# A change to a kernel

A Trainium2 kernel in Tile. Each change is traced through the code before it is run; then its result is given, and at the end why.

## The inputs

From the reference program:

~~~python
D_MODEL = 1024
BATCH = 1
SEQ = 1024
DEPTH = 2
D_MIX = 2 * D_MODEL
EPS = 1e-6
A_WIDTH = D_MIX // 2
A_HEAD_DIM = 64
A_Q_HEADS = A_WIDTH // A_HEAD_DIM
A_KV_HEADS = 4
A_GROUP = A_Q_HEADS // A_KV_HEADS
A_KV_WIDTH = A_KV_HEADS * A_HEAD_DIM
WINDOW = 128
A_BLOCK = 128
B_WIDTH = D_MIX // 4
B_HEADS = 4
B_DK = B_WIDTH // (2 * B_HEADS)
B_DV = B_WIDTH // B_HEADS
B_QK_WIDTH = B_HEADS * B_DK
B_GATE_RANK = 16
B_GATE_TAU = 16.0
B_CHUNK = 16
C_WIDTH = D_MIX // 4
C_GROUP_CH = 16
C_GROUPS = C_WIDTH // C_GROUP_CH
C_STATE = 64
PROJ_SIZES = (A_WIDTH, A_KV_WIDTH, A_KV_WIDTH, A_WIDTH,
              B_QK_WIDTH, B_QK_WIDTH, B_WIDTH, B_GATE_RANK, B_WIDTH,
              C_WIDTH, C_WIDTH)
PROJ_COLS = sum(PROJ_SIZES)
kernel_name = "hybrid_swa_gla_s5_parallel_heads"
_drawn_inputs = setup_inputs
def setup_inputs(seed: int = 0) -> dict:
    key = jax.random.key(seed)
    ks = jax.random.split(key, 24)
    L, D = DEPTH, D_MODEL
    nrm = lambda k, shape, s: jax.random.normal(k, shape, jnp.float32) * s
    n_idx = jnp.arange(C_STATE, dtype=jnp.float32)
    return {
        "x": nrm(ks[0], (BATCH, SEQ, D), 1.0),
        "c": nrm(ks[1], (BATCH, D), 1.0),
        "w_mod": nrm(ks[2], (L, D, 3 * D), D ** -0.5),
        "b_mod": nrm(ks[3], (L, 3 * D), 0.02),
        "g_pre": 1.0 + nrm(ks[4], (L, D), 0.02),
        "g_post": 1.0 + nrm(ks[5], (L, D), 0.02),
        "w_in": nrm(ks[6], (L, D, PROJ_COLS), D ** -0.5),
        "attn_sinks": nrm(ks[7], (L, A_Q_HEADS), 0.5),
        "gla_w_alpha": nrm(ks[8], (L, B_GATE_RANK, B_QK_WIDTH), B_GATE_RANK ** -0.5),
        "gla_b_alpha": nrm(ks[9], (L, B_QK_WIDTH), 0.1),
        "gla_norm_g": 1.0 + nrm(ks[10], (L, B_WIDTH), 0.02),
        "s5_a_re": -0.5 + nrm(ks[11], (L, C_GROUPS, C_STATE), 0.01),
        "s5_a_im": math.pi * n_idx + nrm(ks[12], (L, C_GROUPS, C_STATE), 0.01),
        "s5_log_dt": jax.random.uniform(ks[13], (L, C_GROUPS), jnp.float32, math.log(1e-3), math.log(1e-1)),
        "s5_b_re": nrm(ks[14], (L, C_GROUPS, C_STATE, C_GROUP_CH), (2 * C_GROUP_CH) ** -0.5),
        "s5_b_im": nrm(ks[15], (L, C_GROUPS, C_STATE, C_GROUP_CH), (2 * C_GROUP_CH) ** -0.5),
        "s5_c_re": nrm(ks[16], (L, C_GROUPS, C_GROUP_CH, C_STATE), (2 * C_STATE) ** -0.5),
        "s5_c_im": nrm(ks[17], (L, C_GROUPS, C_GROUP_CH, C_STATE), (2 * C_STATE) ** -0.5),
        "s5_d": nrm(ks[18], (L, C_WIDTH), 1.0),
        "s5_w_glu": nrm(ks[19], (L, C_WIDTH, C_WIDTH), C_WIDTH ** -0.5),
        "s5_b_glu": nrm(ks[20], (L, C_WIDTH), 0.02),
        "w_out": nrm(ks[21], (L, D_MIX, D), D_MIX ** -0.5),
    }
def setup_inputs(seed=0):
    import zlib
    import numpy as np
    out = dict(_drawn_inputs(seed))
    spreads = {}
    factors = {'g_post': 3.472,
     'gla_norm_g': 6.077,
     's5_a_re': 64.0,
     's5_log_dt': 30.672,
     's5_b_re': 31.8,
     's5_b_im': 31.048,
     's5_c_re': 30.648,
     's5_c_im': 29.6,
     's5_b_glu': 64.0,
     'attn_sinks': 6.368,
     's5_a_im': 8.0}
    for name, (base, spread) in spreads.items():
        noise = np.random.default_rng([zlib.crc32(name.encode()), seed]).standard_normal(out[name].shape)
        drawn = base * np.exp(spread * noise) if base else spread * noise
        out[name] = __import__('jax').numpy.asarray(drawn.astype(out[name].dtype))
    for name, factor in factors.items():
        out[name] = (out[name] * factor).astype(out[name].dtype)
    return out
~~~

## The kernel

This version passes the check below. Parts that the changes do not touch are left out, as marked.

~~~python
import math
from collections import deque
from contextlib import ExitStack
import numpy as np
import concourse.bass as bass
import concourse.tile as tile
from concourse import mybir
from concourse.masks import make_identity
from concourse._compat import with_exitstack
F32 = mybir.dt.float32
F32R = mybir.dt.float32r
BF16 = mybir.dt.bfloat16
U8 = mybir.dt.uint8
I32 = mybir.dt.int32
AF = mybir.ActivationFunctionType
ALU = mybir.AluOpType
AX = mybir.AxisListType
PSUM = bass.MemoryType.PSUM
DRAM = bass.MemoryType.DRAM
P = 128
D = 1024
S = 1024
DEPTH = 2
NT = S // P
KD = D // P
EPS = 1e-6
OFF_AQ, OFF_AK, OFF_AV, OFF_AG = 0, 1024, 1280, 1536
OFF_BQ, OFF_BK, OFF_BV, OFF_BLR, OFF_BG = 2560, 2816, 3072, 3584, 3600
OFF_CU, OFF_CG = 4112, 4624
MIX_A = (0, 1, 2, 3, 4, 5, 13, 15)
MIX_B = (8, 9, 10, 11)
MIX_C = (12, 6, 14, 7)
class Trunk:
    def __init__(self, ctx, tc, ins, out, dbg=None):
        self.ctx, self.tc, self.nc = ctx, tc, tc.nc
        self.i = ins
        self.out = out
        self.dbg = dbg or {}
    def split(self, hi, lo, src):
        self.nc.scalar.copy(hi, src)
        self.nc.vector.tensor_tensor(out=lo, in0=src, in1=hi.bitcast(F32), op=ALU.subtract)
    def setup(self):
        nc, tc, ctx = self.nc, self.tc, self.ctx
        self.cp = ctx.enter_context(tc.tile_pool(name="const", bufs=1))
        self.big = ctx.enter_context(tc.tile_pool(name="big", bufs=1))
        self.wp = ctx.enter_context(tc.tile_pool(name="wp", bufs=1))
        self.lp = ctx.enter_context(tc.tile_pool(name="lp", bufs=2))
        self.dp = ctx.enter_context(tc.tile_pool(name="dp", bufs=1, space=DRAM))
        self.ps = ctx.enter_context(tc.tile_pool(name="ps", bufs=8, space=PSUM))
        self.Hr = self.big.tile([P, 16, S], F32R, name="H")
        self.M = self.big.tile([P, 16, S], F32, name="M")
        self.ident = self.cp.tile([P, P], F32, name="ident")
        make_identity(nc, self.ident)
        self.ones = self.cp.tile([P, P], F32, name="ones")
        nc.vector.memset(self.ones, 1.0)
        self.nhalf = self.cp.tile([P, 16], F32, name="nhalf")
        nc.vector.memset(self.nhalf, -0.5)
        self.vraw = self.M[:, 14:16, :].rearrange("p a b -> p (a b)").rearrange("p (g t n) -> p g t n", g=4, t=NT)
        self.xmid = self.dp.tile([S, D], F32, name="xmid")
        self.ggd = [self.dp.tile([1, D], F32, name=f"gg{l}") for l in range(DEPTH)]
        self.ss = [self.cp.tile([P, 2, KD], F32, name=f"ss{l}") for l in range(DEPTH)]
        self.q, self.credit = deque(), 0.0
    def pool(self, name, bufs=2):
        return self.tc.tile_pool(name=name, bufs=bufs, reuse_waits="tile")
    def psum(self, name="ps"):
        tag, bufs = ("pj", 2) if name == "pj" else ("ps", 6)
        return self.ps.tile([P, 512], F32, tag=tag, name=name, bufs=bufs)
    def queue(self, name, gen, units=4):
        self.q.append([name, gen, units, units > 0])
    def prefetch(self, n=0):
        if len(self.q) > n and self.q[n][3]:
            next(self.q[n][1])
            self.q[n][3] = False
    def unit(self):
        while self.q:
            self.prefetch()
            if next(self.q[0][1], "end") != "end":
                self.q[0][2] -= 1
                if self.q[0][2] <= 2:
                    self.prefetch(1)
                return True
            self.q.popleft()
        return False
    def pump(self, n):
        self.credit += n
        while self.credit >= 1:
            if not self.unit():
                self.credit = 0.0
                return
            self.credit -= 1
    def finish(self, name=None):
        while self.q and (name is None or any(e[0] == name for e in self.q)):
            self.unit()
    def drive(self, main, rate=1.0):
        for n in main:
            self.pump(rate * (1 if n is None else n))
    def rstd(self, ss, n, w=1):
        nc = self.nc
        nc.gpsimd.tensor_scalar(out=ss, in0=ss, scalar1=1.0 / n, scalar2=EPS, op0=ALU.mult, op1=ALU.add)
        nc.gpsimd.tensor_tensor(out=ss, in0=ss, in1=self.nhalf[:, :w], op=ALU.pow)
    def mod_add(self, acc, w, k):
        if k == 0:
            self.nc.vector.tensor_scalar_mul(acc, w, self.cc[:, 0:1])
        else:
            self.nc.vector.scalar_tensor_tensor(out=acc, in0=w, scalar=self.cc[:, k:k + 1], in1=acc,
                                                op0=ALU.mult, op1=ALU.add)
    def mod_cols(self, l, j, accs):
        nc = self.nc
        bm = self.lp.tile([P, KD], F32, name="bm")
# ... lines 110 to 113 left out
        dst = self.ss[l][:, j, :]
        nc.vector.tensor_tensor(out=dst, in0=pm[:, 0:KD], in1=bm, op=ALU.add)
        if j:
            gp = self.lp.tile([P, KD], F32, name="gp")
            nc.sync.dma_start(gp, self.i["g_pre"][l].rearrange("(k p) -> p k", p=P))
            nc.vector.scalar_tensor_tensor(out=dst, in0=dst, scalar=1.0, in1=gp, op0=ALU.add, op1=ALU.mult)
    def mod_part(self, l, j):
# ... lines 121 to 128 left out
        if j < 4:
            bm = self.lp.tile([P, KD], F32, name="bm")
# ... lines 131 to 136 left out
            if j >= 2:
                gp = self.lp.tile([P, KD], F32, name="gp")
# ... lines 139 to 155 left out
    def startup(self):
        nc, i, M = self.nc, self.i, self.M
        self.cc = self.cp.tile([P, KD], F32, name="cc")
        nc.sync.dma_start(self.cc, i["c"].rearrange("o (k p) -> p (o k)", p=P))
        nc.scalar.activation(self.cc, self.cc, AF.Silu)
        def xtile(t):
            x = stage[t]
            ss = self.lp.tile([P, 1], F32, name="ss1", bufs=3)
# ... lines 164 to 177 left out
        def use(n):
            if n < NT:
                return xtile(n)
            k, j = n % KD, 2 - n // KD
            self.mod_add(acc[j], stage[n], k)
            if k == KD - 1:
                self.mod_cols(0, j, lambda k: acc[j][:, k * P:(k + 1) * P])
        acc = [M[:, 14, :], M[:, 15, :]]
        stage = [M[:, 8 + n, :] for n in range(6)]
        stage += [self.sp.tile([P, D], F32, name="stage", bufs=6) for _ in range(6)]
# ... lines 188 to 203 left out
        for sl in (slice(0, 256), slice(256, 512), slice(512, 1024)):
# ... lines 205 to 209 left out
    def prenorm(self, l, x_sb, xn, t):
        nc = self.nc
        shift, gs = self.ss[l][:, 0, :], self.ss[l][:, 1, :]
        junk = self.sp.tile([P, D], BF16, name="junk", tag="junk", bufs=1)
        ss = self.lp.tile([P, 1], F32, name="ss1", bufs=3)
        nc.scalar.activation(junk, x_sb, AF.Square, accum_out=ss)
# ... lines 216 to 218 left out
        v = self.sp.tile([P, KD, P], F32, name="hv", bufs=2)
# ... lines 220 to 234 left out
        sl = slice(t * P, (t + 1) * P)
        self.split(self.Hr[:, 0:KD, sl], self.Hr[:, KD:2 * KD, sl], v)
        yield
    def wraw(self):
        return self.wp.tile([P, 544], F32, name="wraw", tag="wraw", bufs=3)
    def wsplit(self, shape, srcs):
        nc = self.nc
        raw = self.wraw()
        hi = self.wp.tile([P, 544], F32R, name="whi", tag="whi", bufs=4)
        lo = self.wp.tile([P, 544], F32R, name="wlo", tag="wlo", bufs=4)
# ... lines 245 to 259 left out
        for half in range(2):
# ... lines 261 to 272 left out
    def proj_tok(self, l, cols, sink):
        nc = self.nc
        N = sum(n for _, n in cols)
# ... lines 276 to 289 left out
    def attn_consts(self):
        nc = self.nc
        dist = self.cp.tile([P, 2 * P], F32, name="dist")
        nc.gpsimd.iota(dist, pattern=[[-1, 2 * P]], base=P, channel_multiplier=1,
                       allow_small_or_imprecise_dtypes=True)
        nc.gpsimd.affine_select(out=dist, in_=dist, pattern=[[-1, 2 * P]], compare_op=ALU.is_ge,
                                fill=1e34, base=P, channel_multiplier=1)
        nc.gpsimd.affine_select(out=dist, in_=dist, pattern=[[1, 2 * P]], compare_op=ALU.is_ge,
                                fill=1e34, base=-1, channel_multiplier=-1)
        self.dist = dist
        self.slopes = np.exp2(-8.0 * np.arange(1, 17, dtype=np.float32) / np.float32(16)).astype(np.float32)
    def attn_layer(self, l):
        nc = self.nc
        self.sink = self.lp.tile([P, 16], F32, name="sink")
        nc.sync.dma_start(self.sink, self.i["attn_sinks"][l:l + 1, :].to_broadcast([P, 16]))
        nc.gpsimd.tensor_scalar(out=self.sink, in0=self.sink, scalar1=-1.0, scalar2=1.0, op0=ALU.mult, op1=ALU.mult)
        self.kd = self.ap.tile([P, 2, S], F32R, name="kd", bufs=1)
        self.vg = self.ap.tile([P, NT, P], F32R, name="vg", bufs=1)
    def proj_av(self, l):
        nc = self.nc
        self.lr = self.lp.tile([P, NT, 16], F32, name="lr", bufs=1)
        def sink(pj, t):
            nc.scalar.mul(self.vraw[:, :, t, :], pj[:, 0:256].rearrange("p (g n) -> p g n", g=4), 0.5)
            nc.vector.tensor_copy(self.lr[:, t, :], pj[:, 256:272])
        return self.proj_tok(l, [(OFF_AV, 256), (OFF_BLR, 16)], sink)
    def proj_ak(self, l, pair):
        return self.proj_T(l, OFF_AK + pair * P,
                           lambda pj, half, ts_: self.nc.scalar.copy(self.M[:, 12 + pair, ts_], pj))
    def keys(self, g, half):
        nc = self.nc
        sl = slice(half * 512, (half + 1) * 512)
        src = self.M[64 * (g % 2):64 * (g % 2) + 64, 12 + g // 2, sl]
        for e in range(2):
            ps_ = slice(64 * e, 64 * e + 64)
            nc.scalar.copy(self.kd[ps_, 0, sl], src)
            nc.vector.tensor_tensor(out=self.kd[ps_, 1, sl], in0=src, in1=self.kd[ps_, 0, sl].bitcast(F32),
                                    op=ALU.subtract)
    def values(self, g, half):
        ts_ = slice(half * 4, half * 4 + 4)
        self.split(self.vg[:, ts_, 0:64], self.vg[:, ts_, 64:128], self.vraw[:, g, ts_, :])
    def w2(self, name):
        return self.ap.tile([P, 512], F32, name=name, tag="w2", bufs=4)
    def proj_aq(self, l, pair):
        nc = self.nc
        qs = self.qs[pair] = [self.ap.tile([P, 2, 512], F32R, name="qs", bufs=3) for _ in range(2)]
        def sink(pj, half, ts_):
            q = qs[half]
            for h in range(2):
                src = pj[64 * h:64 * h + 64, :]
                nc.scalar.mul(q[0:64, h, :], src, 0.125)
                nc.vector.scalar_tensor_tensor(out=q[64:128, h, :], in0=src, scalar=0.125,
                                               in1=q[0:64, h, :].bitcast(F32),
                                               op0=ALU.mult, op1=ALU.subtract)
        return self.proj_T(l, OFF_AQ + pair * P, sink)
    def advance(self, flight, gen=None):
        if gen is not None:
            flight.append(gen)
        for f in list(flight):
            if next(f, "end") == "end":
                flight.remove(f)
    def attention(self, l, side):
# ... lines 351 to 363 left out
        def enqueue(name):
            if name == "glu":
                self.queue(name, self.s5_glu(l), 0)
            else:
                self.queue(name, make[name[0]](l, int(name[1:])))
        def step(gen):
            if next(gen, "end") != "end":
                flight.append(gen)
        for name in ("q0", "g0", "g1"):
            enqueue(name)
        for half in range(2):
            self.keys(0, half)
            self.values(0, half)
        for pair in range(8):
# ... lines 378 to 382 left out
            bias = self.ap.tile([P, 2, 2 * P], F32, name="bias")
# ... lines 384 to 420 left out
        for _ in side:
            pass
        self.finish()
    def attn_block(self, pair, b, qs, bias):
# ... lines 425 to 427 left out
        k0 = max(b - 1, 0) * P
        n = 2 * P if b else P
        o0 = 2 * P - n
        p = self.ap.tile([P, 2, 2 * P + 1], F32, name="p", bufs=3)
# ... lines 432 to 438 left out
        st = self.ap.tile([P, 4], F32, name="st", bufs=4)
# ... lines 440 to 449 left out
        dg = self.ap.tile([P, 2, P], F32, name="dg", bufs=2)
# ... lines 451 to 454 left out
        pt = self.psum("pT")
        for kt in range(nk):
# ... lines 457 to 459 left out
        ph = self.ap.tile([P, 512], F32R, name="ph", bufs=1)
        pl = self.ap.tile([P, 512], F32R, name="pl", bufs=1)
        self.split(ph[:, 0:nk * 256], pl[:, 0:nk * 256], pt[:, 0:nk * 256])
        yield
        po = self.psum("po")
        for kt in range(nk):
# ... lines 466 to 469 left out
        t2 = self.ap.tile([64, 256], F32, name="t2", bufs=1)
        nc.scalar.copy(t2, po[64:128, 0:256])
        m = self.M[:, MIX_A[pair], b * P:(b + 1) * P]
        o = self.ap.tile([P, P], F32, name="o") if pair < 6 else m
# ... lines 474 to 476 left out
        if pair < 6:
            nc.gpsimd.tensor_tensor(out=m, in0=m, in1=o, op=ALU.mult)
    def gla_consts(self):
        nc = self.nc
        self.lmask = []
        with self.pool("gm") as gp:
            for e in range(7):
                L = 1 << e
                nb = P // (2 * L)
                m = gp.tile([P, nb, L], F32, name="gm")
                nc.gpsimd.memset(m, 1.0)
                nc.gpsimd.affine_select(out=m, in_=m, pattern=[[-2 * L, nb], [0, L]], compare_op=ALU.is_ge,
                                        fill=0.0, base=0, channel_multiplier=1)
                nc.gpsimd.affine_select(out=m, in_=m, pattern=[[2 * L, nb], [0, L]], compare_op=ALU.is_ge,
                                        fill=0.0, base=L - 1, channel_multiplier=-1)
                mu = self.cp.tile([P, nb, L], U8, name=f"lmask{e}")
                nc.gpsimd.tensor_copy(mu, m)
                self.lmask.append(mu)
    def proj_bqk(self, l, j):
        nc = self.nc
        def sink(pj, half, ts_):
            if j < 2:
                nc.scalar.mul(self.M[:, j, ts_], pj, 0.125)
            else:
                nc.scalar.copy(self.M[:, j, ts_], pj)
        return self.proj_T(l, (OFF_BQ if j < 2 else OFF_BK) + (j % 2) * P, sink)
    def proj_bv(self, l, j):
        self.vb = self.M[:, 4:8, :].rearrange("p a b -> p (a b)").rearrange("p (t n) -> p t n", t=NT)
        return self.proj_tok(l, [(OFF_BV + j * 256, 256)], lambda pj, t: self.nc.scalar.copy(
            self.vb[:, t, j * 256:(j + 1) * 256], pj[:, :256]))
    def gla(self, l):
        nc = self.nc
        i = self.i
        wa = self.lp.tile([16, 256], F32, name="wa", bufs=1)
        nc.sync.dma_start(wa, i["gla_w_alpha"][l])
        ba = self.lp.tile([P, 2], F32, name="ba", bufs=1)
        nc.sync.dma_start(ba, i["gla_b_alpha"][l].rearrange("(j p) -> p j", p=P))
        gn = self.lp.tile([P, 4], F32, name="gn", bufs=1)
        nc.sync.dma_start(gn, i["gla_norm_g"][l].rearrange("(j p) -> p j", p=P))
        nc.gpsimd.tensor_scalar(out=gn, in0=gn, scalar1=0.5, scalar2=1.0, op0=ALU.mult, op1=ALU.mult)
        self.gst = {}
        lrT = self.x4("lrT")[0:16, :]
        for h in range(2):
            pl = self.psum("plr")
            for j in range(4):
                nc.tensor.transpose(pl[0:16, j * P:(j + 1) * P], self.lr[:, h * 4 + j, :], self.ident)
            nc.vector.tensor_copy(lrT[:, h * 512:(h + 1) * 512], pl[0:16, :])
        bc = []
        for pr in range(2):
            bc.append((yield from self.gla_decay(pr, wa, ba, lrT)))
        A = [self.gla_a(pr) for pr in range(2)]
        items = [self.gla_states(pr, bc[pr]) for pr in range(2)]
        items += [self.gla_level(pr, e, bc[pr], A[pr]) for e in range(6, -1, -1) for pr in range(2)]
        yield from self.gla_diag(0, A[0])
        yield from self.gla_diag(1, A[1])
        flight = deque()
        while items or flight:
            if items:
                f = items.pop(0)
                next(f)
                flight.append(f)
            if len(flight) > 1 or not items:
                f = flight.popleft()
                if next(f, "end") != "end":
                    flight.appendleft(f)
            yield
        self.finish()
        prev = None
        for pr in range(2):
            for q in range(4):
                f = self.gla_out(pr, q, A[pr], *self.gst[pr], gn)
                next(f)
                yield
                if prev is not None:
                    for _ in prev:
                        pass
                prev = f
            if pr == 0:
                self.queue("k0", self.proj_ak(l, 0))
        for _ in prev:
            pass
    def x4(self, name):
        return self.gp.tile([P, S], F32, tag="X", name=name, bufs=5)
    def gla_decay(self, pr, wa, ba, lrT):
        nc = self.nc
        bc = self.gp.tile([P, S], F32, name="bc", bufs=2)
        for h in range(2):
            ts_ = slice(h * 512, (h + 1) * 512)
            pz = self.psum("pz")
            nc.tensor.matmul(pz, wa[:, pr * P:(pr + 1) * P], lrT[:, ts_], start=True, stop=True)
            ze = self.x4("ze")
            z, e = ze[:, 0:512], ze[:, 512:1024]
            nc.scalar.activation(z, pz, AF.Identity, bias=ba[:, pr:pr + 1])
            nc.vector.scalar_tensor_tensor(out=e, in0=z, scalar=-1.0, in1=z, op0=ALU.mult, op1=ALU.min)
            nc.scalar.activation(e, e, AF.Exp)
            nc.scalar.activation(e, e, AF.Ln, bias=1.0)
            nc.vector.scalar_tensor_tensor(out=e, in0=z, scalar=0.0, in1=e, op0=ALU.min, op1=ALU.subtract)
            for c in range(4):
                cs = slice(h * 512 + c * P, h * 512 + (c + 1) * P)
                nc.vector.tensor_tensor_scan(out=bc[:, cs], data0=self.ones, data1=e[:, c * P:(c + 1) * P],
                                             initial=0.0, op0=ALU.mult, op1=ALU.add)
            yield
        return bc
    def gla_states(self, pr, bc):
        nc, gp = self.nc, self.gp
        qT, kT = self.M[:, pr, :], self.M[:, 2 + pr, :]
        bc3 = bc.rearrange("p (c t) -> p c t", t=P)
        kt = self.x4("kt")
        kt3 = kt.rearrange("p (c t) -> p c t", t=P)
        nc.gpsimd.tensor_tensor(out=kt3, in0=bc3[:, :, P - 1:P].to_broadcast([P, NT, P]), in1=bc3, op=ALU.subtract)
        nc.scalar.activation(kt, kt, AF.Exp, scale=1.0 / 16)
        nc.vector.tensor_tensor(out=kt, in0=kt, in1=kT, op=ALU.mult)
        dec = gp.tile([P, NT], F32, name="dec", bufs=2)
        nc.scalar.activation(dec, bc3[:, :, P - 1], AF.Exp, scale=1.0 / 16)
        yield
        ktok = self.x4("ktok").rearrange("p (c t) -> p c t", t=P)
        for h in range(2):
            pk = self.psum("pk")
            for j in range(4):
                c = h * 4 + j
                nc.tensor.transpose(pk[:, j * P:(j + 1) * P], kt[:, c * P:(c + 1) * P], self.ident)
            nc.scalar.copy(ktok[:, h * 4:h * 4 + 4, :], pk.rearrange("p (c t) -> p c t", t=P))
        yield
        st = gp.tile([P, NT, P], F32, name="st", bufs=2)
        for h in range(2):
            pu = self.psum("pu")
            for j in range(4):
                c = h * 4 + j
                if c == NT - 1:
                    continue
                for e in range(2):
                    nc.tensor.matmul(pu[64 * e:64 * e + 64, j * P:(j + 1) * P], ktok[:, c, 64 * e:64 * e + 64],
                                     self.vb[:, c, (2 * pr + e) * P:(2 * pr + e + 1) * P], start=True, stop=True)
            for j in range(4):
                c = h * 4 + j
                if c == NT - 1:
                    continue
                if c == 0:
                    nc.vector.tensor_copy(st[:, 1, :], pu[:, 0:P])
                else:
                    nc.vector.scalar_tensor_tensor(out=st[:, c + 1, :], in0=st[:, c, :], scalar=dec[:, c:c + 1],
                                                   in1=pu[:, j * P:(j + 1) * P], op0=ALU.mult, op1=ALU.add)
            yield
        self.gst[pr] = st, bc
    def gla_a(self, pr):
        if pr == 0:
            return self.M[:, 12:14, :].rearrange("p a b -> p (a b)").rearrange("p (a t) -> p a t", t=P)
        return self.gp.tile([P, 16, P], F32, name="A", bufs=1)
    def gla_diag(self, pr, A):
        nc = self.nc
        qT, kT = self.M[:, pr, :], self.M[:, 2 + pr, :]
        idb = self.ident.unsqueeze(1).to_broadcast([P, 4, P])
        for q in range(4):
            pa = self.psum("pa")
            for j in range(4):
                e, c = divmod(q * 4 + j, NT)
                cs = slice(c * P, (c + 1) * P)
                nc.tensor.matmul(pa[:, j * P:(j + 1) * P], kT[64 * e:64 * e + 64, cs], qT[64 * e:64 * e + 64, cs],
                                 start=True, stop=True)
            nc.vector.tensor_tensor(out=A[:, q * 4:q * 4 + 4, :], in0=pa.rearrange("p (a t) -> p a t", t=P),
                                    in1=idb, op=ALU.mult)
            if q % 2:
                yield
    def gla_level(self, pr, e_, bc, A):
        nc = self.nc
        qT, kT = self.M[:, pr, :], self.M[:, 2 + pr, :]
        L = 1 << e_
        nb = P // (2 * L)
        X = self.x4("X")
        v = lambda T: T.rearrange("p (b h t) -> p b h t", h=2, t=L)
        Xv, Bv, qv, kv = v(X), v(bc), v(qT), v(kT)
        ref = Bv[:, :, 0, L - 1:L].to_broadcast([P, S // (2 * L), L])
        nc.gpsimd.tensor_tensor(out=Xv[:, :, 0, :], in0=ref, in1=Bv[:, :, 0, :], op=ALU.subtract)
        nc.gpsimd.tensor_tensor(out=Xv[:, :, 1, :], in0=Bv[:, :, 1, :], in1=ref, op=ALU.subtract)
        nc.scalar.activation(X, X, AF.Exp, scale=1.0 / 16)
        nc.vector.tensor_tensor(out=Xv[:, :, 0, :], in0=Xv[:, :, 0, :], in1=kv[:, :, 0, :], op=ALU.mult)
        nc.vector.tensor_tensor(out=Xv[:, :, 1, :], in0=Xv[:, :, 1, :], in1=qv[:, :, 1, :], op=ALU.mult)
        if e_ == 0:
            nc.scalar.activation(bc, bc, AF.Exp, scale=1.0 / 16)
            nc.gpsimd.tensor_tensor(out=bc, in0=bc, in1=qT, op=ALU.mult)
        yield
        for e in range(2):
            pa = self.psum("pa")
            for c in range(NT):
                xs = X[64 * e:64 * e + 64, c * P:(c + 1) * P]
                nc.tensor.matmul(pa[:, c * 64:(c + 1) * 64], xs,
                                 xs.rearrange("p (b h t) -> p b h t", h=2, t=L)[:, :, 1, :], start=True, stop=True)
            dst = A[:, e * NT:(e + 1) * NT, :].rearrange("p a (b h t) -> p a b h t", h=2, t=L)
            nc.vector.copy_predicated(dst[:, :, :, 1, :], self.lmask[e_].unsqueeze(1).to_broadcast([P, NT, nb, L]),
                                      pa.rearrange("p (a b t) -> p a b t", a=NT, t=L))
    def gla_out(self, pr, q, A, st, qe, gn):
        nc, gp = self.nc, self.gp
        if True:
            po = self.psum("po")
            for j in range(4):
                a = q * 4 + j
                e, c = divmod(a, NT)
                hd = 2 * pr + e
                dst = po[:, j * P:(j + 1) * P]
                nc.tensor.matmul(dst, A[:, a, :], self.vb[:, c, hd * P:(hd + 1) * P], start=True, stop=(c == 0))
                if c:
                    nc.tensor.matmul(dst, qe[64 * e:64 * e + 64, c * P:(c + 1) * P], st[64 * e:64 * e + 64, c, :],
                                     start=False, stop=True)
            sq = gp.tile([P, P], BF16, name="sq", bufs=1)
            ss = gp.tile([P, 4], F32, name="gss", bufs=2)
            po3 = po.rearrange("p (a t) -> p a t", t=P)
            for j in range(4):
                nc.scalar.activation(sq, po3[:, j, :], AF.Square, accum_out=ss[:, j:j + 1])
            self.rstd(ss, P, 4)
            on = self.x4("on")[:, 0:512].rearrange("p (a t) -> p a t", t=P)
            nc.vector.tensor_tensor(out=on, in0=po3, in1=ss.unsqueeze(2).to_broadcast([P, 4, P]), op=ALU.mult)
            yield
            pt = self.psum("pt")
            for j in range(4):
                nc.tensor.transpose(pt[:, j * P:(j + 1) * P], on[:, j, :], self.ident)
            hd = 2 * pr + q // 2
            m = self.M[:, MIX_B[hd], (q % 2) * 512:(q % 2 + 1) * 512]
            nc.vector.scalar_tensor_tensor(out=m, in0=pt, scalar=gn[:, hd:hd + 1], in1=m,
                                           op0=ALU.mult, op1=ALU.mult)
    def small(self, name):
        return self.st.tile([P, 64], F32, name=name, bufs=1)
    def exp_exact(self, out, x):
        v = self.nc.vector
        t, k, r = self.small("xe_t"), self.small("xe_k"), self.small("xe_r")
        ki = self.st.tile([P, 64], I32, name="xe_i", bufs=1)
        kj = self.st.tile([P, 64], I32, name="xe_j", bufs=1)
# ... lines 703 to 719 left out
        v.tensor_copy(out, t)
    def sincos(self, sn, cs, x):
        v = self.nc.vector
        k, r, h2, a, b = (self.small("sc_" + c) for c in "krhab")
# ... lines 724 to 734 left out
        def poly(t, n0):
            cf = [(-1) ** j / math.factorial(n0 + 2 * j) for j in range(1, 8)]
            v.tensor_scalar(out=t, in0=h2, scalar1=cf[-1], scalar2=None, op0=ALU.mult)
            for c in cf[-2::-1]:
                v.scalar_tensor_tensor(out=t, in0=t, scalar=c, in1=h2, op0=ALU.add, op1=ALU.mult)
# ... lines 740 to 746 left out
    def renorm(self, c, s_):
        v = self.nc.vector
        a, b = self.small("rn_a"), self.small("rn_b")
        v.tensor_tensor(out=a, in0=c, in1=c, op=ALU.mult)
        v.tensor_tensor(out=b, in0=s_, in1=s_, op=ALU.mult)
        v.tensor_tensor(out=a, in0=a, in1=b, op=ALU.add)
        v.tensor_scalar(out=a, in0=a, scalar1=-0.5, scalar2=1.5, op0=ALU.mult, op1=ALU.add)
        v.tensor_tensor(out=c, in0=c, in1=a, op=ALU.mult)
        v.tensor_tensor(out=s_, in0=s_, in1=a, op=ALU.mult)
    def square(self, co, so, c, s_):
        v = self.nc.vector
        a, b = self.small("sq_a"), self.small("sq_b")
        v.tensor_tensor(out=a, in0=c, in1=c, op=ALU.mult)
        v.tensor_tensor(out=b, in0=s_, in1=s_, op=ALU.mult)
        v.scalar_tensor_tensor(out=so, in0=c, scalar=2.0, in1=s_, op0=ALU.mult, op1=ALU.mult)
        v.tensor_tensor(out=co, in0=a, in1=b, op=ALU.subtract)
    def s5_consts(self):
        self.tab = [self.dp.tile([16, P, 4, 256], F32, name=f"s5tab{l}") for l in range(DEPTH)]
        self.turn = [self.dp.tile([P, 2, 16, P], F32, name=f"s5turn{l}") for l in range(DEPTH)]
        self.tabT = [self.dp.tile([P, 32, P], F32, name=f"s5tabT{l}") for l in range(DEPTH)]
        self.kpad = [self.dp.tile([32, 16, 15, 16], F32, name=f"s5k{l}") for l in range(DEPTH)]
        self.ud = [self.dp.tile([8, P, P], F32, name=f"s5u{c}") for c in range(4)]
        self.yd = [self.dp.tile([8, P, P], F32, name=f"s5y{c}") for c in range(4)]
        self.pold = [self.dp.tile([P, 50, 32], F32, name=f"s5p{l}") for l in range(DEPTH)]
        self.rho = self.cp.tile([P, 64], F32, name="rho")
    def s5_load(self):
        nc, i = self.nc, self.i
        self.ain = self.st.tile([64, 2, 64], F32, name="ain", bufs=1)
        nc.sync.dma_start(self.ain[:, 0, :], i["s5_a_re"].rearrange("l g p -> (l g) p"))
        nc.sync.dma_start(self.ain[:, 1, :], i["s5_a_im"].rearrange("l g p -> (l g) p"))
        self.dt = self.small("dt")
        for l in range(DEPTH):
            nc.sync.dma_start(self.dt[:, 32 * l:32 * l + 32], i["s5_log_dt"][l:l + 1, :].to_broadcast([P, 32]))
    def s5_poles(self):
        nc = self.nc
        v, g_ = nc.vector, nc.gpsimd
        st, ain, dt = self.st, self.ain, self.dt
        pa = self.psum("pa5")
# ... lines 785 to 798 left out
        W = st.tile([P, 50, 64], F32, name="W", bufs=1)
# ... lines 800 to 845 left out
    def s5_tables(self, l):
        nc = self.nc
        v, g_ = nc.vector, nc.gpsimd
        st, i = self.st, self.i
        pw = st.tile([P, 50, 32], F32, name="pw", bufs=1)
# ... lines 851 to 853 left out
        bx = [st.tile([P, 32, 16], F32, name=f"bx{j}", tag="t2", bufs=5) for j in range(2)]
# ... lines 855 to 860 left out
        bf = [st.tile([P, 32, 16], F32, name=f"bf{j}", tag="t2", bufs=5) for j in range(2)]
        tw = st.tile([P, 32, 16], F32, name="tw", tag="t2", bufs=5)
        bc = lambda t: t.unsqueeze(2).to_broadcast([P, 32, 16])
# ... lines 864 to 870 left out
        cin = st.tile([P, 4, P], F32, name="cin", bufs=1)
        nc.sync.dma_start(cin[:, :, 0:64], i["s5_c_re"][l].rearrange("(a g) c p -> (g c) a p", a=4))
        nc.sync.dma_start(cin[:, :, 64:128], i["s5_c_im"][l].rearrange("(a g) c p -> (g c) a p", a=4))
        cx = [st.tile([P, 32, 16], F32, name=f"cx{j}", tag="t2", bufs=5) for j in range(2)]
# ... lines 875 to 885 left out
        def out_tab(q, slot, t, eng):
            eng.dma_start(tabv[:, q * 4:(q + 1) * 4, slot, :], t.rearrange("p (b g) n -> p b (g n)", b=4))
        def powmul(dst, x, y, gs, pr_, pi_, k0):
            shp = [P, 8, 8, 16]
            pwr = pr_[:, k0:k0 + 8, gs].rearrange("p s g -> p g s").unsqueeze(3).to_broadcast(shp)
            pwi = pi_[:, k0:k0 + 8, gs].rearrange("p s g -> p g s").unsqueeze(3).to_broadcast(shp)
            d4 = dst.rearrange("p g (s c) -> p g s c", c=16)
            t2 = st.tile([P, 8, 8, 16], F32, name="pm_t", bufs=1)
            v.tensor_tensor(out=d4, in0=pwr, in1=x[:, gs, :].unsqueeze(2).to_broadcast(shp), op=ALU.mult)
            v.tensor_tensor(out=t2, in0=pwi, in1=y[:, gs, :].unsqueeze(2).to_broadcast(shp), op=ALU.mult)
            v.tensor_tensor(out=d4, in0=d4, in1=t2, op=ALU.add)
        def blocks(q):
            gs = slice(q * 8, q * 8 + 8)
            E = st.tile([P, 8, P], F32, name="E", bufs=2)
            powmul(E, bf[0], bf[1], gs, qr_, qi_, 0)
            yield
            O = st.tile([P, 8, P], F32, name="O", tag="t4", bufs=2)
            O2 = st.tile([P, 8, P], F32, name="O2", tag="t4", bufs=2)
# ... lines 904 to 909 left out
            G = st.tile([P, 8, P], F32, name="G", tag="t4", bufs=2)
            G2 = st.tile([P, 8, P], F32, name="G2", tag="t4", bufs=2)
# ... lines 912 to 926 left out
        tcs = st.tile([P, 2, 7, 16], F32, name="tcs", bufs=1)
# ... lines 928 to 930 left out
        def turns(q):
            gs = slice(q * 4, q * 4 + 4)
            cs = st.tile([P, 4, P], F32, name="cs", bufs=1)
            sn = st.tile([P, 4, P], F32, name="sn", bufs=1)
            t3 = st.tile([P, 2, 4, 64], F32, name="rt", bufs=1)
# ... lines 936 to 967 left out
        R = st.tile([P, 32, 16], F32, name="R", bufs=1)
        v.tensor_copy(R, pk.rearrange("p (g c) -> p g c", c=16))
        dc = st.tile([P, 32], F32, name="dc", bufs=1)
        v.memset(dc, 0.0)
        nc.sync.dma_start(dc[112:128], i["s5_d"][l].rearrange("(g c) -> c g", c=16))
        dd = st.tile([P, 32, 16], F32, name="dd", tag="t2", bufs=5)
# ... lines 974 to 976 left out
        zt = st.tile([16, 112], F32, name="zt", bufs=1)
# ... lines 978 to 984 left out
    def proj_cu(self, l, ct):
        nc = self.nc
        ut = self.gp.tile([P, S], F32, name="ut", bufs=1).rearrange("p (t n) -> p t n", t=8)
        def sink(pj, half, ts_):
            nc.scalar.copy(ut.rearrange("p t n -> p n t")[:, half * 64:half * 64 + 64, :],
                           pj.rearrange("p (n t) -> p n t", t=8))
        yield from self.proj_T(l, OFF_CU + ct * P, sink)
        nc.scalar.dma_start(self.ud[ct].rearrange("t p n -> p t n"), ut)
    def s5_step(self, l, n, flight):
        for room in range(2):
            if n >= room and (n - room) % 3 == 0:
                bb = (n - room) // 3 * 2 + room
                if bb < 16:
                    flight.append(self.s5_scan(l, bb, room))
        for f in list(flight):
            if next(f, "end") == "end":
                flight.remove(f)
    def s5_scan(self, l, bb, room):
# ... lines 1003 to 1008 left out
        U = room[:, 1792:2048].rearrange("p (g n) -> p g n", g=2)
# ... lines 1010 to 1034 left out
        py = self.psum("py")
# ... lines 1036 to 1043 left out
    def y_load(self, l, ct):
        self.nc.sync.dma_start(self.M[:, MIX_C[ct], :].rearrange("p (t n) -> p t n", t=8),
                               self.yd[ct].rearrange("t p n -> p t n"))
    def s5_glu(self, l):
        nc = self.nc
        v, i = nc.vector, self.i
        bg = self.lp.tile([P, 4], F32, name="bglu", bufs=1)
# ... lines 1051 to 1056 left out
        for half in range(2):
# ... lines 1058 to 1072 left out
    def gate(self, l, c0, slot):
        nc = self.nc
        def sink(pj, half, ts_):
            m = self.M[:, slot, ts_]
            nc.scalar.activation(m, pj, AF.Tanh, scale=0.5)
            nc.vector.scalar_tensor_tensor(out=m, in0=m, scalar=1.0, in1=pj, op0=ALU.add, op1=ALU.mult)
        return self.proj_T(l, c0, sink)
    def gate_b(self, l, j):
        return self.gate(l, OFF_BG + j * P, MIX_B[j])
    def gate_a(self, l, pair):
        if pair < 6:
            return self.gate(l, OFF_AG + pair * P, MIX_A[pair])
        return self.gate_late(l, OFF_AG + pair * P,
                              lambda half: (self.M[:, MIX_A[pair], half * 512:(half + 1) * 512], lambda t: t), 1.0)
    def gate_c(self, l, ct):
        return self.gate_late(l, OFF_CG + ct * P, lambda half: (
            self.M[:, MIX_C[ct], :].rearrange("p (t n) -> p n t", t=8)[:, half * 64:half * 64 + 64, :],
            lambda t: t.rearrange("p (n t) -> p n t", t=8)), 0.25)
    def gate_late(self, l, c0, part, f):
        nc = self.nc
        def sink(pj, half, ts_):
            t = self.w2("sgate")
            nc.scalar.activation(t, pj, AF.Tanh, scale=0.5)
            nc.vector.scalar_tensor_tensor(out=t, in0=t, scalar=1.0, in1=pj, op0=ALU.add, op1=ALU.mult)
            m, view = part(half)
            nc.vector.scalar_tensor_tensor(out=m, in0=view(t), scalar=f, in1=m, op0=ALU.mult, op1=ALU.mult)
        return self.proj_T(l, c0, sink)
    def mix_split(self, slot, t0, t1):
        n = (t1 - t0) * P
        hi = self.sp.tile([P, n], F32R, name="mhi", tag="mhi", bufs=3)
        lo = self.sp.tile([P, n], F32R, name="mlo", tag="mlo", bufs=3)
        if slot not in MIX_C:
            self.split(hi, lo, self.M[:, slot, t0 * P:t1 * P])
        else:
            self.split(hi.rearrange("p (n t) -> p n t", t=8), lo.rearrange("p (n t) -> p n t", t=8),
                       self.M[:, slot, :].rearrange("p (t n) -> p n t", t=8)[:, t0 * 16:t1 * 16, :])
        return hi, lo
    def out_proj(self, l):
# ... lines 1111 to 1114 left out
        gg = self.sp.tile([P, D], F32, name="gg", bufs=1)
# ... lines 1116 to 1142 left out
    def residual(self, l, gg, t, y0, y1):
        nc, sp = self.nc, self.sp
        ss = sp.tile([P, 2], F32, name="yss", bufs=3)
        rs = sp.tile([P, 1], F32, name="yrs", bufs=3)
        junk = sp.tile([P, D], BF16, name="junk", tag="junk", bufs=1)
        yn = sp.tile([P, D], F32, name="yn", bufs=3)
# ... lines 1149 to 1153 left out
        x_sb = sp.tile([P, D], F32, name="x_sb", bufs=2)
# ... lines 1155 to 1159 left out
        dst = self.out[0] if l == DEPTH - 1 else self.xmid
# ... lines 1161 to 1181 left out
        for _ in tail:
# ... lines 1183 to 1219 left out
def trunk_kernel(ctx, tc, ins, out):
    Trunk(ctx, tc, ins, out).run()
_INS = ["x", "c", "w_mod", "b_mod", "g_pre", "g_post", "w_in", "attn_sinks", "gla_w_alpha", "gla_b_alpha",
        "gla_norm_g", "s5_a_re", "s5_a_im", "s5_log_dt", "s5_b_re", "s5_b_im", "s5_c_re", "s5_c_im",
        "s5_d", "s5_w_glu", "s5_b_glu", "w_out"]
_OUTS = [((1, 1024, 1024), "float32")]
def kernel(**inputs):
# ... lines 1227 to 1233 left out
    for name in _INS:
        a = _np.ascontiguousarray(inputs[name])
        arrays[f"in_{name}_dram"] = a
        args[name] = nc.dram_tensor(f"in_{name}_dram", a.shape, _mybir.dt.from_np(a.dtype), kind="ExternalInput").ap()
    outs = []
    for i, (shape, dtype) in enumerate(_OUTS):
        dt = _mybir.dt.from_np(_np.dtype(dtype))
        outs.append(nc.dram_tensor(f"out_{i}_dram", shape, dt, kind="ExternalOutput").ap())
# ... lines 1242 to 1246 left out
~~~

## The check

Each version is built for the chip and then run in the instruction-level simulator with its race detector on. The run must end, and the outputs must be finite and agree with the reference within bounds. A version can fail by a data race, a semaphore race, a deadlock, NaN or inf, wrong values, a read of memory that it has not written, or a refusal by the build. The simulator fills memory that was never written with NaN and refuses most reads of bytes that still belong to an earlier tile. Tile gives a tile its slot at its first write; tiles of one tag take their slots in the order in which the code first writes them, while other ready work may be reordered; a deadlock over slots is found when the kernel is built.

## Change 1, to the kernel above

~~~diff
--- before.py
+++ after.py
@@ -479,6 +479,10 @@
     def gla_consts(self):
         nc = self.nc
         self.lmask = []
+        self.heads = self.cp.tile([P, 2], F32, name="heads")
+        nc.vector.memset(self.heads, 0.0)
+        for e in range(2):
+            nc.vector.memset(self.heads[64 * e:64 * e + 64, e:e + 1], 1.0)
         with self.pool("gm") as gp:
             for e in range(7):
                 L = 1 << e
@@ -525,6 +529,11 @@
         for pr in range(2):
             bc.append((yield from self.gla_decay(pr, wa, ba, lrT)))
         A = [self.gla_a(pr) for pr in range(2)]
+        self.xq = [self.gp.tile([P, 2, 512], F32, name=f"xq{j}", bufs=1) for j in range(2)]
+        for x in self.xq:
+            for e in range(2):
+                nc.gpsimd.memset(x[64 * e:64 * e + 64, 1 - e, :], 0.0)
+        self.nxq = 0
         items = [self.gla_states(pr, bc[pr]) for pr in range(2)]
         items += [self.gla_level(pr, e, bc[pr], A[pr]) for e in range(6, -1, -1) for pr in range(2)]
         yield from self.gla_diag(0, A[0])
@@ -544,7 +553,9 @@
         prev = None
         for pr in range(2):
             for q in range(4):
-                f = self.gla_out(pr, q, A[pr], *self.gst[pr], gn)
+                if q % 2 == 0:
+                    qe = self.gla_query(pr, q // 2, bc[pr])
+                f = self.gla_out(pr, q, A[pr], self.gst[pr], qe, gn)
                 next(f)
                 yield
                 if prev is not None:
@@ -556,7 +567,7 @@
         for _ in prev:
             pass
     def x4(self, name):
-        return self.gp.tile([P, S], F32, tag="X", name=name, bufs=5)
+        return self.gp.tile([P, S], F32, tag="X", name=name, bufs=4)
     def gla_decay(self, pr, wa, ba, lrT):
         nc = self.nc
         bc = self.gp.tile([P, S], F32, name="bc", bufs=2)
@@ -597,7 +608,7 @@
                 nc.tensor.transpose(pk[:, j * P:(j + 1) * P], kt[:, c * P:(c + 1) * P], self.ident)
             nc.scalar.copy(ktok[:, h * 4:h * 4 + 4, :], pk.rearrange("p (c t) -> p c t", t=P))
         yield
-        st = gp.tile([P, NT, P], F32, name="st", bufs=2)
+        st = gp.tile([P, NT - 1, P], F32, name="st", bufs=2)
         for h in range(2):
             pu = self.psum("pu")
             for j in range(4):
@@ -612,31 +623,36 @@
                 if c == NT - 1:
                     continue
                 if c == 0:
-                    nc.vector.tensor_copy(st[:, 1, :], pu[:, 0:P])
+                    nc.vector.tensor_copy(st[:, 0, :], pu[:, 0:P])
                 else:
-                    nc.vector.scalar_tensor_tensor(out=st[:, c + 1, :], in0=st[:, c, :], scalar=dec[:, c:c + 1],
+                    nc.vector.scalar_tensor_tensor(out=st[:, c, :], in0=st[:, c - 1, :], scalar=dec[:, c:c + 1],
                                                    in1=pu[:, j * P:(j + 1) * P], op0=ALU.mult, op1=ALU.add)
             yield
-        self.gst[pr] = st, bc
+        self.gst[pr] = st
+    def next_xq(self):
+        self.nxq += 1
+        return self.xq[self.nxq % 2]
+    def gla_query(self, pr, half, bc):
+        xq = self.next_xq()
+        sl = slice(half * 512, half * 512 + 512)
+        for e in range(2):
+            h = slice(64 * e, 64 * e + 64)
+            self.nc.vector.tensor_tensor(out=xq[h, e, :], in0=bc[h, sl], in1=self.M[h, pr, sl], op=ALU.mult)
+        return xq
     def gla_a(self, pr):
         if pr == 0:
             return self.M[:, 12:14, :].rearrange("p a b -> p (a b)").rearrange("p (a t) -> p a t", t=P)
         return self.gp.tile([P, 16, P], F32, name="A", bufs=1)
     def gla_diag(self, pr, A):
         nc = self.nc
-        qT, kT = self.M[:, pr, :], self.M[:, 2 + pr, :]
-        idb = self.ident.unsqueeze(1).to_broadcast([P, 4, P])
-        for q in range(4):
-            pa = self.psum("pa")
-            for j in range(4):
-                e, c = divmod(q * 4 + j, NT)
-                cs = slice(c * P, (c + 1) * P)
-                nc.tensor.matmul(pa[:, j * P:(j + 1) * P], kT[64 * e:64 * e + 64, cs], qT[64 * e:64 * e + 64, cs],
-                                 start=True, stop=True)
-            nc.vector.tensor_tensor(out=A[:, q * 4:q * 4 + 4, :], in0=pa.rearrange("p (a t) -> p a t", t=P),
-                                    in1=idb, op=ALU.mult)
-            if q % 2:
-                yield
+        qk = self.x4("qk")
+        nc.vector.tensor_tensor(out=qk, in0=self.M[:, pr, :], in1=self.M[:, 2 + pr, :], op=ALU.mult)
+        yield
+        pd = self.psum("pd")
+        for c in range(NT):
+            nc.tensor.matmul(pd[:, 2 * c:2 * c + 2], qk[:, c * P:(c + 1) * P], self.heads, start=True, stop=True)
+        nc.vector.tensor_tensor(out=A, in0=self.ident.unsqueeze(1).to_broadcast([P, 16, P]),
+                                in1=pd[:, 0:16].unsqueeze(2).to_broadcast([P, 16, P]), op=ALU.mult)
     def gla_level(self, pr, e_, bc, A):
         nc = self.nc
         qT, kT = self.M[:, pr, :], self.M[:, 2 + pr, :]
@@ -650,48 +666,51 @@
         nc.gpsimd.tensor_tensor(out=Xv[:, :, 1, :], in0=Bv[:, :, 1, :], in1=ref, op=ALU.subtract)
         nc.scalar.activation(X, X, AF.Exp, scale=1.0 / 16)
         nc.vector.tensor_tensor(out=Xv[:, :, 0, :], in0=Xv[:, :, 0, :], in1=kv[:, :, 0, :], op=ALU.mult)
-        nc.vector.tensor_tensor(out=Xv[:, :, 1, :], in0=Xv[:, :, 1, :], in1=qv[:, :, 1, :], op=ALU.mult)
+        xq = self.next_xq()
+        for e in range(2):
+            h = slice(64 * e, 64 * e + 64)
+            nc.vector.tensor_tensor(out=xq[h, e, :].rearrange("p (b t) -> p b t", t=L), in0=Xv[h, :, 1, :],
+                                    in1=qv[h, :, 1, :], op=ALU.mult)
         if e_ == 0:
             nc.scalar.activation(bc, bc, AF.Exp, scale=1.0 / 16)
-            nc.gpsimd.tensor_tensor(out=bc, in0=bc, in1=qT, op=ALU.mult)
-        yield
-        for e in range(2):
+        yield
+        for h in range(2):
             pa = self.psum("pa")
-            for c in range(NT):
-                xs = X[64 * e:64 * e + 64, c * P:(c + 1) * P]
-                nc.tensor.matmul(pa[:, c * 64:(c + 1) * 64], xs,
-                                 xs.rearrange("p (b h t) -> p b h t", h=2, t=L)[:, :, 1, :], start=True, stop=True)
-            dst = A[:, e * NT:(e + 1) * NT, :].rearrange("p a (b h t) -> p a b h t", h=2, t=L)
+            for j in range(4):
+                c = h * 4 + j
+                nc.tensor.matmul(pa[:, j * P:(j + 1) * P], X[:, c * P:(c + 1) * P], xq[:, :, c * 64:(c + 1) * 64],
+                                 start=True, stop=True)
+            dst = A[:, h * NT:(h + 1) * NT, :].rearrange("p a (b h t) -> p a b h t", h=2, t=L)
             nc.vector.copy_predicated(dst[:, :, :, 1, :], self.lmask[e_].unsqueeze(1).to_broadcast([P, NT, nb, L]),
                                       pa.rearrange("p (a b t) -> p a b t", a=NT, t=L))
     def gla_out(self, pr, q, A, st, qe, gn):
         nc, gp = self.nc, self.gp
-        if True:
-            po = self.psum("po")
-            for j in range(4):
-                a = q * 4 + j
-                e, c = divmod(a, NT)
-                hd = 2 * pr + e
-                dst = po[:, j * P:(j + 1) * P]
-                nc.tensor.matmul(dst, A[:, a, :], self.vb[:, c, hd * P:(hd + 1) * P], start=True, stop=(c == 0))
-                if c:
-                    nc.tensor.matmul(dst, qe[64 * e:64 * e + 64, c * P:(c + 1) * P], st[64 * e:64 * e + 64, c, :],
-                                     start=False, stop=True)
-            sq = gp.tile([P, P], BF16, name="sq", bufs=1)
-            ss = gp.tile([P, 4], F32, name="gss", bufs=2)
-            po3 = po.rearrange("p (a t) -> p a t", t=P)
-            for j in range(4):
-                nc.scalar.activation(sq, po3[:, j, :], AF.Square, accum_out=ss[:, j:j + 1])
-            self.rstd(ss, P, 4)
-            on = self.x4("on")[:, 0:512].rearrange("p (a t) -> p a t", t=P)
-            nc.vector.tensor_tensor(out=on, in0=po3, in1=ss.unsqueeze(2).to_broadcast([P, 4, P]), op=ALU.mult)
-            yield
-            pt = self.psum("pt")
-            for j in range(4):
-                nc.tensor.transpose(pt[:, j * P:(j + 1) * P], on[:, j, :], self.ident)
-            hd = 2 * pr + q // 2
-            m = self.M[:, MIX_B[hd], (q % 2) * 512:(q % 2 + 1) * 512]
-            nc.vector.scalar_tensor_tensor(out=m, in0=pt, scalar=gn[:, hd:hd + 1], in1=m,
+        po = self.psum("po")
+        for j in range(4):
+            a = q * 4 + j
+            c, e = divmod(a, 2)
+            hd = 2 * pr + e
+            dst = po[:, j * P:(j + 1) * P]
+            nc.tensor.matmul(dst, A[:, a, :], self.vb[:, c, hd * P:(hd + 1) * P], start=True, stop=(c == 0))
+            if c:
+                nc.tensor.matmul(dst, qe[:, e, c % 4 * P:(c % 4 + 1) * P], st[:, c - 1, :], start=False, stop=True)
+        sq = gp.tile([P, P], BF16, name="sq", bufs=1)
+        ss = gp.tile([P, 4], F32, name="gss", bufs=2)
+        po3 = po.rearrange("p (a t) -> p a t", t=P)
+        for j in range(4):
+            nc.scalar.activation(sq, po3[:, j, :], AF.Square, accum_out=ss[:, j:j + 1])
+        self.rstd(ss, P, 4)
+        on = self.x4("on")[:, 0:512].rearrange("p (a t) -> p a t", t=P)
+        nc.vector.tensor_tensor(out=on, in0=po3, in1=ss.unsqueeze(2).to_broadcast([P, 4, P]), op=ALU.mult)
+        yield
+        pt = self.psum("pt")
+        for j in range(4):
+            nc.tensor.transpose(pt[:, j * P:(j + 1) * P], on[:, j, :], self.ident)
+        pt3 = pt.rearrange("p (c e t) -> p c e t", e=2, t=P)
+        for e in range(2):
+            hd = 2 * pr + e
+            m = self.M[:, MIX_B[hd], q * 256:(q + 1) * 256].rearrange("p (c t) -> p c t", t=P)
+            nc.vector.scalar_tensor_tensor(out=m, in0=pt3[:, :, e, :], scalar=gn[:, hd:hd + 1], in1=m,
                                            op0=ALU.mult, op1=ALU.mult)
     def small(self, name):
         return self.st.tile([P, 64], F32, name=name, bufs=1)
~~~

### Trace

1. Hunks in order.
- `gla_consts`: new `heads` [128, 2] F32 in `cp`, memset to 0, then 1.0 at partitions 64e..64e+63, column e.
- `gla`: two tiles `xq0`, `xq1` [128, 2, 512] F32, bufs=1 in `gp`; GpSimd zeroes the cross blocks; counter `nxq`.
- `gla` output loop: `gla_query` at q = 0 and 2.
- `x4`: tag "X" goes from 5 slots to 4.
- `gla_states`: `st` becomes NT-1 deep, indices shifted down by one.
- `next_xq`, `gla_query`: new, alternate `self.xq[self.nxq % 2]`.
- `gla_diag`: new "X" tile `qk`, eight 2-column matmuls into `pd`.
- `gla_level`: queries go to `xq`; four matmuls of 128 columns per half; A's index becomes 2c+e.
- `gla_out`: index `divmod(a, 2)`, 128-partition contraction against `st[:, c - 1, :]`, output written per head.

2. `heads` and `gla_diag`. Who writes `heads` first? The memsets in `gla_consts`, under that name. `qk[:, chunk].T @ heads` gives column e the sum of q·k over partitions 64e..64e+63, so `pd[:, 2c+e]` is the diagonal score. Do eight `start=True` matmuls in one bank spoil each other? The Trainium skill's PSUM page says `first_mm` clears bits and not data, and nothing here accumulates later; the columns are disjoint. `ident` times the broadcast gives A[:, 2c+e, :] its diagonal. VectorE takes one PSUM input and one SBUF input. Closed.

3. `st`. c = 0 writes st[0]; c = 1 reads st[0] and writes st[1]; c = 6 writes st[6]; c = 7 is skipped. Readers use st[c-1] for c = 1..7, which is 0..6. In range and written.

4. `gla_level` indexing. For h = 1, j = 3, c = 7: `xq[:, :, 448:512]` is [128, 2, 64], 128 columns, e-major. `pa` viewed with a = 8 is 2j+e, and dst is A[:, 8:16], which is 2c+e. They agree. The second half of X now holds a bare exponential of a non-positive argument, finite; those rows fall outside `lmask`, whose rows for block b are 2Lb..2Lb+L-1. The zero halves of `xq` separate the two heads. The shapes close.

5. `gla_out`. q = 3, j = 3: a = 15, c = 7, e = 1, column 7 % 4 = 3 of the half q // 2 = 1, st[6]. The output goes to q*256 of MIX_B[hd], chunks 6 and 7. Matches the query's half.

6. Space. `xq` adds 8192 bytes per partition; X gives back 4096, `st` 1024; `heads` adds 32 with padding. Net 3104. gp before: 20480 + 8192 + 8192 + 64 + 8192 + 256 + 64 + 4096 = 49536. The sum is near 209500 before and near 212600 after, against about 208 KiB. Printed lines fit narrowly; pools of the left-out lines cannot be added, so nothing is concluded.

7. Are four "X" slots enough in the flight loop? Run it by hand. Items: S0, S1, L(6,0), L(6,1), L(5,0), L(5,1), L(4,0), ... `gla_states` yields after `kt`, after `ktok`, after each half of `st`, and then ends.
- Trip 1: push S0 (kt0). One in flight, no advance.
- Trip 2: push S1 (kt1); S0 writes ktok0.
- Trip 3: push L(6,0), tile X1; S0 emits `pu` h=0.
- Trip 4: push L(6,1), X2; S0 emits `pu` h=1.
- Trip 5: push L(5,0), X3; S0 ends.
- Trip 6: push L(5,1), X4; S1 advances: ktok1.
- Trips 7, 8, 9: push X5, X6, X7; S1 emits `pu` twice, then ends.
- Trip 10: push L(3,1), X8; only now does L(6,0) emit its matmuls, X1's last readers.

First writes in tag order: kt0, kt1, ktok0, X1, X2, X3, X4, ktok1, X5, ...

8. Follow the slots. kt0 goes after its transposes, ktok0 after the `pu` matmuls of trip 4, so X3 is served with kt1, X1, X2 live. X4 needs kt1's slot; kt1's transposes read only kt1 and write `pk`, so they can be scheduled ahead and free it. Then ktok1 is next. Holders: X1, X2, X3, X4, all four slots. ktok1 needs one of them released.

9. Can X1 be released before ktok1 is written? Its readers are L(6,0)'s matmuls into `pa`, of PSUM tag "ps". In that tag S1's `pu` tiles come before this `pa` in code order, and the `pu` matmuls read ktok1. So ktok1 waits for X1, X1 for `pa`, `pa` for the first write of `pu`, and `pu` for ktok1. X2, X3 and X4 have their readers later still. With five slots, ktok1 would take the slot that kt1 leaves, and X5 would wait only for S1's own `pu` matmuls, so the old count just sufficed.

10. Is there a second link, independent of PSUM order? The two `xq` tiles are fixed and rotate at each push. L(6,0) sets nxq = 1 and takes xq[1]; L(6,1) takes xq[0]; L(5,0) in trip 5 takes xq[1] again, then L(4,0) and L(3,0). L(6,0)'s matmuls, emitted in trip 10, read `xq[:, :, c * 64:(c + 1) * 64]` of xq[1], last written by L(3,0) from X7. The release of X1 thus depends on X5 and X7 having been written, and those come after ktok1 in the slot queue. This closes the same cycle without any appeal to PSUM.

11. That rotation is also a value fault: in program order L(6,0) would multiply its keys by the level-3 queries. It could appear only if the kernel were built and ran to the end.

12. `gla_query` at the end: it alternates after all levels have been emitted, reads bc after level 0's Exp and q from M[:, pr, :]; each operand pair starts at partition 64e, so the quadrants match. What the queued generators write in between is in left-out lines and is not judged.

13. Weighing. The slot cycle follows from the emission order alone and holds on every schedule, and such a cycle is found when the kernel is built, before any value is computed. The overwritten queries rank second, since they need a run. The space margin is thin but not shown to break. The forecast is a deadlock over the "X" slots.

Verdict before the run: it deadlocks (chance of passing: 3 in 100).

### Result

The version deadlocked.

~~~text
DeadlockException: Deadlock detected!
Tile bm_6692 (needed by I-6693, InstDMACopy from kernel.py::131) is waiting for a slot of tag 'bm' (without tag= or offset=, a tile's tag is its name) of pool 'lp' (bufs=2); all of that tag's slots are held by bm_5583, bm_6186.
Tile gn_11272 (needed by I-11273, InstDMACopy from kernel.py::519) is waiting for a slot of tag 'gn' (without tag= or offset=, a tile's tag is its name) of pool 'lp' (bufs=1); all of that tag's slots are held by gn_2191.
Tile bglu_15089 (needed by I-15090, InstDMACopy from kernel.py::1070) is waiting for a slot of tag 'bglu' (without tag= or offset=, a tile's tag is its name) of pool 'lp' (bufs=1); all of that tag's slots are held by bglu_6134.
Tile ktok_2562 (needed by I-2568, InstTensorCopy from kernel.py::609) is waiting for a slot of tag 'X' of pool 'gla' (bufs=4); all of that tag's slots are held by X_2458, X_2492, X_2535, X_2555.
Tile pj_3481 (needed by I-3482, InstMatmult from kernel.py::266) is waiting for a slot of tag 'pj' (without tag= or offset=, a tile's tag is its name) of pool 'ps' (bufs=2); all of that tag's slots are held by pj_3300, pj_3380.
Tile whi_3579 (needed by I-3582, InstTensorCopy from kernel.py::40) is waiting for a slot of tag 'whi' (without tag= or offset=, a tile's tag is its name) of pool 'wp' (bufs=4); all of that tag's slots are held by whi_3470, whi_3476, whi_3511, whi_3517.
Tile wraw_3678 (needed by I-3681, InstDMACopy from kernel.py::251) is waiting for a slot of tag 'wraw' (without tag= or offset=, a tile's tag is its name) of pool 'wp' (bufs=3); all of that tag's slots are held by wraw_3578, wraw_3584, wraw_3661.
If the tiles on a line above must be live at the same time, raise bufs= for their tag or give some of them another tag.
  line 1261, in kernel: with _tile.TileContext(nc) as tc:
~~~

## Trying a fix

Steps 8 to 10 found it: ktok_2562 is S1's `ktok1`, and X_2458, X_2492, X_2535, X_2555 are their X1 to X4, filling the four slots of "X". Capping `flight` at two generators cures this and step 11's overwritten `xq`; a fifth slot would leave the latter.

~~~diff
--- before.py
+++ after.py
@@ -541,5 +541,5 @@
         flight = deque()
         while items or flight:
-            if items:
+            if items and len(flight) < 2:
                 f = items.pop(0)
                 next(f)
~~~

S0 now runs to its end beside S1 alone, and S1 beside L(6,0) alone, so at most three "X" tiles are live in code order. Each level emits its matmuls before the next push takes its `xq` again. The loop still makes 23 trips, one advance in each but the first, so the pace of queued work is kept. The risks are the thin SBUF margin and a conflict of `gla_query`'s late reads with left-out lines. Chance of passing: 86 in 100.

The patched version passed the check.

The pass shows that the version builds and that its values, `gla_query`'s late reads included, stay within bounds; it was not run on a chip. The patch cures the fault and keeps every hunk of the change. It gives up, in code order, every level started beside the first `gla_states`, and more than one level started beside the second or beside an older level. A fifth "X" slot alone would not only leave step 11's overwritten `xq`: it would deadlock too, since X7 could be written only after two of X1 to X6 were released, and by step 10 X1's readers wait for what L(3,0) writes from X7, while the readers of X2 to X6 wait for later levels still. More "X" slots and as many `xq` tiles as levels in flight would need more SBUF than step 6's sum leaves.

## Why change 1 failed

The rule is that tiles of one tag are first written in code order, as the stated check says, and a slot returns only after its tile's last access. A tile therefore must not wait for a slot whose last reader waits for that tile itself or for something queued behind it.

What protected these lines before the change was the fifth "X" slot, and matmuls that read their queries from X itself, so that no level's reads hung on a tile which later levels rewrite.

On a chip. The build stops while the instructions are being ordered, so no program exists and nothing reaches a chip.

The trace in hindsight. The forecast was right. Step 7 decided it: its hand run puts the second `ktok` behind four X tiles, exactly the holders printed. Steps 9 and 10 then give two correct cycles.

The second fault, step 11's overwritten queries, is real in the failing order, though no run showed it. The patched version does not have it: each level's matmuls are emitted before a later push rewrites its `xq` tile.

Step 6 left space open. The patched version allocates the same tiles with the same `bufs` and was built, so they fit. Steps 6 and 12 stopped honestly at left-out lines; the verdict did not rest on them.

To carry over. When a change lowers `bufs` of a tag, or puts a few fixed tiles under generators kept in flight, run the loop by hand and count how many tiles are written before the oldest one's last reader is emitted. Check that this reader needs nothing queued later in the same tag.
